# A change to a kernel

A Trainium2 kernel in raw Bass. Each change is traced through the code before it is run; then its result is given, and at the end why.

## The inputs

From the reference program:

~~~python
D_MODEL = 1024
BATCH = 1
SEQ = 512
DEPTH = 2
DEC_BATCH = 8
DEC_SEQ = 1
PAST_LEN = 512
PAGE_SIZE = 128
D_MIX = D_MODEL
ATTN_WIDTH = D_MIX // 2
CONV_CH = D_MIX - ATTN_WIDTH
HEAD_DIM = 64
N_HEADS = ATTN_WIDTH // (2 * HEAD_DIM)
N_SUB = 2 * N_HEADS
V_DIM = 2 * HEAD_DIM
ROT_DIM = HEAD_DIM // 4
ROPE_THETA = 500000.0
CONV_W = 31
CONV_BUF = CONV_W - 1
N_GROUPS = 4
EXP_PER_GROUP = 4
N_EXPERTS = N_GROUPS * EXP_PER_GROUP
TOP_K = 2
D_EXPERT = D_MODEL // 2
Q_BLOCK = 128
EPS = 1e-6
D_IN = 3 * ATTN_WIDTH + 2 * CONV_CH
kernel_name = 'hymba_diffattn_conformer_hiermoe_step'
_drawn_inputs = setup_inputs
def setup_inputs(seed: int = 0) -> dict:
    key = jax.random.key(seed)
    ks = jax.random.split(key, 32)
    f = jnp.float32
    n_pages = PAST_LEN // PAGE_SIZE
    n_phys = (DEC_BATCH * n_pages * 5) // 4
    nrm = lambda k, shape, s: jax.random.normal(k, shape, f) * s
    perm = jax.random.permutation(ks[5], n_phys)[:DEC_BATCH * n_pages]
    return {
        'x_prompt': nrm(ks[0], (BATCH, SEQ, D_MODEL), 1.0),
        'x_sample': nrm(ks[1], (DEC_BATCH, DEC_SEQ, D_MODEL), 1.0),
        'cache_k': nrm(ks[2], (DEPTH, n_phys, PAGE_SIZE, N_SUB, HEAD_DIM), 1.0),
        'cache_v': nrm(ks[3], (DEPTH, n_phys, PAGE_SIZE, N_HEADS, V_DIM), 1.0),
        'state_conv': nrm(ks[4], (DEPTH, DEC_BATCH, CONV_BUF, CONV_CH), 0.5),
        'page_table': perm.reshape(DEC_BATCH, n_pages).astype(jnp.int32),
        'norm1_g': 1.0 + nrm(ks[6], (DEPTH, D_MODEL), 0.02),
        'w_in': nrm(ks[7], (DEPTH, D_MODEL, D_IN), D_MODEL ** -0.5),
        'q_norm_g': 1.0 + nrm(ks[8], (DEPTH, HEAD_DIM), 0.02),
        'k_norm_g': 1.0 + nrm(ks[9], (DEPTH, HEAD_DIM), 0.02),
        'lam_q1': nrm(ks[10], (DEPTH, HEAD_DIM), 0.1),
        'lam_k1': nrm(ks[11], (DEPTH, HEAD_DIM), 0.1),
        'lam_q2': nrm(ks[12], (DEPTH, HEAD_DIM), 0.1),
        'lam_k2': nrm(ks[13], (DEPTH, HEAD_DIM), 0.1),
        'subln_g': 1.0 + nrm(ks[14], (DEPTH, V_DIM), 0.02),
        'conv_w': nrm(ks[15], (DEPTH, CONV_W, CONV_CH), CONV_W ** -0.5),
        'conv_b': nrm(ks[16], (DEPTH, CONV_CH), 0.02),
        'conv_ln_g': 1.0 + nrm(ks[17], (DEPTH, CONV_CH), 0.02),
        'conv_ln_b': nrm(ks[18], (DEPTH, CONV_CH), 0.02),
        'w_out': nrm(ks[19], (DEPTH, D_MIX, D_MODEL), D_MIX ** -0.5),
        'norm2_g': 1.0 + nrm(ks[20], (DEPTH, D_MODEL), 0.02),
        'w_router_group': nrm(ks[21], (DEPTH, D_MODEL, N_GROUPS), D_MODEL ** -0.5),
        'w_router_expert': nrm(ks[22], (DEPTH, D_MODEL, N_EXPERTS), D_MODEL ** -0.5),
        'w_gate': nrm(ks[23], (DEPTH, N_EXPERTS, D_MODEL, D_EXPERT), D_MODEL ** -0.5),
        'w_up': nrm(ks[24], (DEPTH, N_EXPERTS, D_MODEL, D_EXPERT), D_MODEL ** -0.5),
        'w_down': nrm(ks[25], (DEPTH, N_EXPERTS, D_EXPERT, D_MODEL), D_EXPERT ** -0.5),
    }
def setup_inputs(seed=0):
    import zlib
    import numpy as np
    out = dict(_drawn_inputs(seed))
    spreads = {}
    factors = {'subln_g': 15.433,
     'conv_ln_g': 7.567,
     'conv_ln_b': 16.23,
     'q_norm_g': 4.775,
     'lam_q1': 2.728,
     'lam_k1': 3.981,
     'norm2_g': 7.205}
    for name, (base, spread) in spreads.items():
        noise = np.random.default_rng([zlib.crc32(name.encode()), seed]).standard_normal(out[name].shape)
        drawn = base * np.exp(spread * noise) if base else spread * noise
        out[name] = __import__('jax').numpy.asarray(drawn.astype(out[name].dtype))
    for name, factor in factors.items():
        out[name] = (out[name] * factor).astype(out[name].dtype)
    return out
~~~

## The kernel

This version passes the check below. Parts that the changes do not touch are left out, as marked.

~~~python
import math
from contextlib import ExitStack
import numpy as np
import concourse.bass as bass
from concourse import mybir
ALU = mybir.AluOpType
ACT = mybir.ActivationFunctionType
AX = mybir.AxisListType.X
F32 = mybir.dt.float32
BF16 = mybir.dt.bfloat16
I32 = mybir.dt.int32
U32 = mybir.dt.uint32
P = 128
D = 1024
KC = D // P
SEQ, DEC = 512, 8
TOK = SEQ + DEC
TILES = SEQ // P + 1
SAMPLE = TILES - 1
DEPTH = 2
HEADS, SUBS, HD, VD = 4, 8, 64, 128
AW = 512
# ... lines 23 to 25 left out
TAPS = 31
BUF = TAPS - 1
TAPS_STEP = 15
CH = 4
GROUPS, EPG, EXPERTS = 4, 4, 16
# ... lines 31 to 34 left out
ROT = 8
THETA = 500000.0
RSQRT_SEED = 0x5F3759DF
SLOTS = 6
# ... lines 39 to 43 left out
FIXED = 2
# ... lines 45 to 49 left out
PAY = 10
# ... lines 51 to 78 left out
    for name, width in (("ident", P), ("before", P), ("ones", P), ("causal", P), ("iota", P),
                        ("cos", TILES * ROT), ("sin", TILES * ROT), ("own_seq", DEC * SUBS),
                        ("row_seq", DEC), ("pair", DEC * HEADS), ("even", 1), ("odd", 1), ("in_seq", 4), ("fold", 32),
                        ("pad_row", 1), ("valid", TILES), ("expert_of", EXPERTS * SPILL_J),
                        ("spill_j", EXPERTS * SPILL_J), ("spill_no", MAX_SPILL),
                        ("tile_pay", TILES * 3), ("eps", 1), ("tie", EXPERTS), ("rank_at", EXPERTS), ("shift", EXPERTS), ("upper", 1), ("lower_pad", 1),
# ... lines 85 to 88 left out
def const_table():
    where, width = const_layout()
# ... lines 91 to 151 left out
def hybrid_step(nc, a, o, x_rows, xn_rows):
# ... lines 153 to 165 left out
    with ExitStack() as ctx:
        def sb(name, shape, dt=F32):
            return ctx.enter_context(nc.sbuf_tensor(name, shape, dt))
        def sem(name):
            return ctx.enter_context(nc.semaphore(name))
        x = sb("x", [P, TILES, D])
        feat = sb("feat", [P, KC, TOK])
        ring = sb("ring", [P, SLOTS, KC * AW])
        w_last = sb("w_last", [P, KC * AW])
        v_rows = sb("v_rows", [P, TILES, AW])
        qk_t = sb("qk_t", [P, 2, HEADS, AW])
        u_t = sb("u_t", [P, CH, BUF + SEQ])
        conv = sb("conv", [P, CH, TOK])
        probs = sb("probs", [P, 4, AW])
        const = sb("const", [P, const_width])
        def cs(name, rows=P):
            at, width = where[name]
            return const[0:rows, at:at + width]
        ident = cs("ident")
        ones = cs("ones")
# ... lines 186 to 191 left out
        qk_rows = ring[:, 4, 0:4 * AW].rearrange("p (b s n) -> p b s n", b=2, s=2)
        qk_sq = ring[:, 4, 4 * AW:6 * AW].rearrange("p (s n) -> p s n", s=2)
        state = qk_t[0:4 * BUF, :, :, :].rearrange("p a h n -> p (a h) n")[:, 2:4, :]
        state_w = v_rows[0:4 * BUF, 3, :]
        conv_w_rows = v_rows[0:TAPS, 1, :]
        u_last = qk_t[0:BUF, 0, 0, :]
        u_new = qk_t[0:DEC, 0, 1, :]
        qk_new = qk_t[0:DEC, 0, 2, :]
        o_rows = u_t[:, 0, BUF:]
# ... lines 201 to 207 stand in the diff
        xe = qk_flat[:, 0:2 * D].rearrange("p (s n) -> p s n", s=2)
        ye = qk_flat[:, 2 * D:4 * D].rearrange("p (s n) -> p s n", s=2)
        xe_t = probs_flat.rearrange("p (s c n) -> p s c n", s=2, n=P)
# ... lines 211 to 215 left out
        conv_flat = conv[:, :, :].rearrange("p c n -> p (c n)")
        vec_rows = probs[0:32, 2, 0:P]
        lam_vec = probs[:, 2, P:P + 4 * HD].rearrange("p (s n) -> p s n", n=HD)
# ... lines 219 to 221 left out
        head_rows = sb("head_rows", [P, 2, HD])
        lam_rows = sb("lam_rows", [P, 2])
        conv_w = sb("conv_w", [P, CH, TAPS])
        w_route = sb("w_route", [P, KC, GROUPS + EXPERTS])
        u_smp = sb("u_smp", [P, CH, DEC])
# ... lines 227 to 234 left out
        rope = ring[:, 4, 6 * AW:7 * AW].rearrange("p (s n) -> p s n", s=4)
        mx = sb("mx", [P, 2, 2])
        zs = sb("zs", [P, 2, 2])
        rz = sb("rz", [P, 2, 2, HEADS])
        sn = sb("sn", [DEC, SUBS])
        sn_x = sb("sn_x", [DEC, DEC * SUBS])
# ... lines 241 to 267 left out
        pair_bank = [ctx.enter_context(nc.psum_tensor(f"pair{i}", [P, 2, 512], F32)) for i in range(2)]
        bank = [pair_bank[i // 2][:, i % 2, :] for i in range(4)]
# ... lines 270 to 304 left out
        smp_ok = sem("smp_ok")
# ... lines 306 to 308 left out
        ut_ok = sem("ut_ok")
# ... lines 310 to 314 left out
        qk_free = sem("qk_free")
        qk_ok = sem("qk_ok")
# ... lines 317 to 319 left out
        qkt_ok = sem("qkt_ok")
# ... lines 321 to 332 left out
        dec_in = sem("dec_in")
# ... lines 334 to 345 left out
        conv_ok = sem("conv_ok")
# ... lines 347 to 350 left out
        std_ok = sem("std_ok")
# ... lines 352 to 398 left out
        order = [SAMPLE] + list(range(SAMPLE))
        rows_of = [P] * SAMPLE + [DEC]
        items = [(qt, h) for qt in range(SAMPLE) for h in range(HEADS)]
        def cols(t):
            return slice(t * P, t * P + rows_of[t])
        def halves_of(u):
            return [slice(0, HALF), slice(HALF, P)] if u in PAIRED else [slice(0, P)]
        def adds_before(l, u):
            return 16 * (1 + l * EXPERTS + places_of(u)[0])
# ... lines 408 to 413 stand in the diff
        def load_heads(eng, l):
            eng.dma_start(head_rows[:, :, :].rearrange("p s n -> p (s n)"),
                          a["heads"][l:l + 1, 0:2 * HD].to_broadcast([P, 2 * HD])).then_inc(heads_in, 16)
            eng.dma_start(lam_vec.rearrange("p s n -> p (s n)"),
                          a["heads"][l:l + 1, 2 * HD:].to_broadcast([P, 4 * HD])).then_inc(heads_in, 16)
            eng.dma_start(lam_rows[:, :], a["lam_init"][l:l + 1].to_broadcast([P, 2])).then_inc(heads_in, 16)
        def load_state(eng, l):
# ... lines 421 to 423 left out
            for j in range(4):
                eng.dma_start(state_w[j * BUF:(j + 1) * BUF, :], a["conv_w"][l, 0:BUF, :]).then_inc(state_in, 16)
# ... lines 426 to 429 left out
        def _(sp):
            def unit(weights, s, load, l):
                dst = slots[s].rearrange("p (c n) -> p c n", n=weights.shape[3])
# ... lines 433 to 450 left out
            for l in range(DEPTH):
# ... lines 452 to 475 left out
                def query(b, half):
                    sp.dma_start(q_rep[:, half, :], q_scr[bass.ds(b, 1)].to_broadcast([P, AW])).then_inc(q_in[half], 16)
# ... lines 478 to 494 left out
                sp.dma_start(w_last[:, :].rearrange("p (c n) -> p c n", n=D),
                             w_out[bass.ds(l, 1), :, 4:KC, :].rearrange("a p c n -> p (a c) n")).then_inc(last_in, 16)
# ... lines 497 to 555 left out
            sp.dma_start(o["y_prompt"].rearrange("b s d -> (b s) d"), x_rows[0:SEQ, :]).then_inc(final_out, 16)
            sp.dma_start(o["y_sample"].rearrange("b s d -> (b s) d"), x_rows[SEQ:TOK, :]).then_inc(final_out, 16)
# ... lines 558 to 563 left out
        def _(pe):
            def turn(dst, src, rows):
                return pe.transpose(dst, src, ident[0:rows, 0:rows])
# ... lines 567 to 570 left out
            with pe.Fori(0, DEPTH) as l:
# ... lines 572 to 591 left out
                for c in range(CH):
                    if c >= 2:
                        pe.wait_ge(u_ok, l * CH + c - 1)
# ... lines 595 to 609 left out
                pe.matmul(bank[7][0:1, 0:1], ones[:, 0:1], ones[:, 0:1], start=True, stop=True).then_inc(su_ps, 1)
# ... lines 611 to 623 left out
                def qkv(i, ks=range(KC)):
                    t = order[i]
                    if i < 2:
                        pe.wait_ge(u_ok, l * CH + 3 + i)
                    if i >= 2:
                        pe.wait_ge(qk_free, l * TILES + i - 1)
                    if i >= 1:
                        pe.wait_ge(v_ok, l * TILES + i)
                    dst = (bank[2 * (i % 2)], bank[2 * (i % 2) + 1], bank[4])
                    for k in ks:
                        for j in range(3):
                            if i == 0 and k == 0:
                                pe.wait_ge(slot_in[j], l * 16 * loads_of(j) + 16)
                            mm = pe.matmul(dst[j][rows_at(t, j), :], feat[:, k, cols(t)],
                                           ring[:, j, k * AW:(k + 1) * AW], start=(k == 0), stop=(k == KC - 1))
                            if i == TILES - 1 and k == KC - 1:
                                mm.then_inc(slot_used[j], 1)
                    if ks[-1] < KC - 1:
                        return
                    if i == TILES - 1:
                        pe.wait_ge(qkt_ok, l * SAMPLE + 2)
                        mm = pe.matmul(bank[6][0:1, 0:1], ones[:, 0:1], ones[:, 0:1], start=True, stop=True)
                    mm.then_inc(qkv_ps, 1)
                def turn_qk(i):
                    pe.wait_ge(qk_ok, l * TILES + i + 1)
                    if i >= 2:
# ... lines 650 to 659 stand in the diff
                        mm = turn(bank[6][0:DEC, c * P:(c + 1) * P], u_smp[:, c, :], P)
                    mm.then_inc(ut_ps, 1)
                qkv(0)
# ... lines 663 to 706 stand in the diff
                    pe.wait_ge(a_ok, l * 16 + n + 1)
                    if n >= 1:
                        pe.wait_ge(at_ok, l * 16 + n)
                    if n == 0:
                        pe.wait_ge(v_ok, l * TILES + TILES)
                    for c in range(qt + 1):
                        mm = turn(bank[4][:, c * P:(c + 1) * P], probs[:, 2 * (n % 2), c * P:(c + 1) * P], P)
                    mm.then_inc(at_ps, 1)
                def values(n):
                    qt, h = items[n]
# ... lines 717 to 722 stand in the diff
                    mm.then_inc(pv_ps, 1)
                def turn_o(qt):
                    pe.wait_ge(o_ok, l * 2 * SAMPLE + 2 * qt + 2)
                    if qt >= 1:
                        pe.wait_ge(ot_ok, l * SAMPLE + qt)
                    else:
                        pe.wait_ge(dec_m, l + 1)
                    for h in range(HEADS):
                        mm = turn(bank[7][:, h * P:(h + 1) * P], o_rows[:, h * P:(h + 1) * P], P)
                    mm.then_inc(ot_ps, 1)
# ... lines 733 to 738 stand in the diff
                    pe.matmul(bank[7][0:DEC * SUBS, 0:1], sn_x[:, :], ones[0:DEC, 0:1], start=True, stop=True)\
                        .then_inc(dec_s, 1)
                def sampled_weights():
# ... lines 742 to 747 left out
                def sampled_new_values():
                    pe.wait_ge(dec_ok, l + 1)
                    pe.sem_inc(tick, 1)
                    pe.matmul(bank[5][0:DEC * HEADS, :], a_new, v_rows[0:DEC, SAMPLE, :], start=True, stop=False)
                def sampled_values(b):
                    for j in range(PAGES):
                        slot = (b % 2) * PAGES + j
                        pe.wait_ge(page_in[slot], l * 128 + (b // 2) * 16 + 80)
                        mm = pe.matmul(bank[5][32 * j:32 * j + DEC * HEADS, :], a_wide[:, b, j, :], pages[:, slot, :],
                                       start=(b == 0 and j > 0), stop=(b == DEC - 1))
                    mm.then_inc(v_used, 1)
                scores(0)
                scores(1)
# ... lines 761 to 767 stand in the diff
                        turn_o(n // 4 - 1)
                    if n == 5:
                        sampled_scores()
# ... lines 771 to 778 left out
                pe.matmul(bank[2][0:1, 0:1], ones[:, 0:1], ones[:, 0:1], start=True, stop=True).then_inc(dec_o, 1)
# ... lines 780 to 786 left out
                def sampled_norms():
                    pe.wait_ge(dec_q, l + 1)
                    pe.matmul(bank[5][:, 0:32], ones, o_dec[:, 1, :], start=True, stop=True).then_inc(dec_r, 1)
# ... lines 790 to 842 left out
                width = TILES * EXPERTS
# ... lines 844 to 982 left out
        def _(act):
# ... lines 984 to 991 left out
            with act.Fori(0, DEPTH) as l:
# ... lines 993 to 1014 left out
                for c in range(CH):
                    act.wait_ge(u_ps, l * CH + c + 1)
                    if c >= 2:
                        act.wait_ge(u_ok, l * CH + c - 1)
                    act.activation(sig_rows[:, c % 2, :], bank[2 * (c % 2) + 1][:, :], ACT.Sigmoid).then_inc(sig_ok, 1)
                act.wait_ge(su_ps, l * 2 + 1)
                for half in range(2):
                    last = act.activation(su_rows[:, half, :], bank[5 + half][:, :], ACT.Copy)
                last.then_inc(su_ok, 1)
# ... lines 1024 to 1027 left out
                def rows_of_u():
                    act.wait_ge(ut_ps, l + 1)
                    act.activation(u_last, bank[5][0:BUF, :], ACT.Copy)
                    act.activation(u_new, bank[6][0:DEC, :], ACT.Copy).then_inc(ut_ok, 1)
                    act.wait_ge(ut_ok, l + 1)
# ... lines 1033 to 1038 left out
                def squares(i):
                    t = order[i]
                    n = rows_of[t]
                    act.wait_ge(qkv_ps, l * TILES + i + 1)
                    act.activation(v_rows[0:n, t, :], bank[4][rows_at(t, 2), :], ACT.Copy).then_inc(v_ok, 1)
                    for j in range(2):
                        for h in range(SUBS):
                            act.activation(qk_sq[0:n, j, h * HD:(h + 1) * HD],
                                           bank[2 * (i % 2) + j][rows_at(t, j), h * HD:(h + 1) * HD], ACT.Square,
                                           accum_out=ss[0:n, SUBS * j + h:SUBS * j + h + 1])
                    act.drain()
                    if i >= 1:
                        act.wait_ge(qk_free, l * TILES + i)
                    root(rs[0:n, 0:16], ss[0:n, 0:16], 1.0 / HD, n).then_inc(qsq_ok, 1)
                    act.wait_ge(v_ok, l * TILES + i + 1)
                    dst = v_sample[at_l] if t == SAMPLE else v_prompt[at_l][:, t]
                    act.dma_start(dst.rearrange("a p n -> (a p) n"), v_rows[0:n, t, :]).then_inc(v_out, 16)
                def keys_out(i):
                    t = order[i]
                    n = rows_of[t]
                    act.wait_ge(qk_ok, l * TILES + i + 1)
                    dst = k_sample[at_l] if t == SAMPLE else k_prompt[at_l][:, t]
                    if i == 0:
                        act.dma_start(q_scr, qk_rows[0:DEC, 0, 0, :]).then_inc(q_out, 16)
                    act.dma_start(dst.rearrange("a p n -> (a p) n"), qk_rows[0:n, i % 2, 1, :]).then_inc(k_out[i % 2], 16)
                    if i >= 1:
                        act.wait_ge(qkt_ps, l * SAMPLE + i)
                        if i == 1:
# ... lines 1067 to 1073 stand in the diff
                    for g in range(PAGES):
                        for h in range(SUBS):
                            row = qk_prod[:, b % 2, g, h * HD:(h + 1) * HD]
                            act.activation(row, row, ACT.Copy, accum_out=sc_dec[:, g, b * SUBS + h:b * SUBS + h + 1])
                    act.drain().then_inc(prod_read[b % 2], 1)
                squares(0)
                keys_out(0)
                squares(1)
                rows_of_u()
                score_sums(0)
                def squares_of_conv():
                    act.wait_ge(xc_ok, l + 1)
                    for c in range(CH):
# ... lines 1087 to 1103 stand in the diff
                    act.wait_ge(max_ok, l * 16 + n + 1)
# ... lines 1105 to 1111 stand in the diff
                def weights_out(n):
                    qt, h = items[n]
                    width = (qt + 1) * P
# ... lines 1115 to 1119 left out
                    act.activation(att_t[:, n % 2, 0:width], bank[4][:, 0:width], ACT.Copy).then_inc(at_ok, 1)
                def heads_out(qt):
                    act.wait_ge(ot_ps, l * SAMPLE + qt + 1)
                    act.activation(feat[:, 0:HEADS, cols(qt)], bank[7][:, :].rearrange("p (h n) -> p h n", h=HEADS),
# ... lines 1124 to 1133 stand in the diff
                                       accum_out=small[0:DEC * SUBS, 10:11]).then_inc(dec_e, 1)
                    if n % 4 == 2 and n > 4:
                        heads_out(n // 4 - 1)
                act.wait_ge(dec_o, l + 1)
                act.wait_ge(cn_ok, l * 2 + 2)
                for c in range(CH):
                    last = act.activation(feat[:, 4 + c, :], conv[:, c, :], ACT.Silu, bias=vec[:, LB + c:LB + c + 1],
                                          scale=vec[:, LG + c:LG + c + 1])
                last.then_inc(cat_ok, 1)
                act.activation(o_wide, bank[5][:, :], ACT.Copy).then_inc(dec_w, 1)
# ... lines 1144 to 1186 left out
                with act.If(n_spill > 0):
                    with act.Fori(0, n_spill) as i:
# ... lines 1189 to 1192 left out
                        act.activation(hid_t[:, 0, :, :], bank[6][:, :].rearrange("p (c n) -> p c n", c=FC), ACT.Copy)\
                            .then_inc(sp_htok, 1)
                        act.wait_ge(sp_dn, m + 1)
                        act.activation(ye[:, 0, 0:F], bank[0][:, :], ACT.Copy, scale=gate[:, UNITS:UNITS + 1])\
                            .then_inc(sp_y, 1)
        @block.gpsimd
        def _(pool):
            pool.dma_start(x_rows[TOK:TOK + P, :], a["x_prompt"].rearrange("b s d -> (b s) d")[0:P, :])\
# ... lines 1201 to 1207 stand in the diff
                        pool.wait_ge(q_in[half], l * 64 + g * 16 + 16)
                        pool.wait_ge(prod_read[half], l * 4 + g + 1)
                        pool.tensor_tensor(
# ... lines 1211 to 1216 stand in the diff
                def gather(e):
                    b = e % 2
# ... lines 1219 to 1223 left out
                    pool.indirect_dma_start(out=xe[:, b, :], out_offset=None, in_=xn_rows[:, :],
                                            in_offset=bass.IndirectOffsetOnAxis(ap=rows_g[:, e:e + 1], axis=0),
                                            bounds_check=TOK - 1, oob_is_err=False).then_inc(xe_in[b], 16)
# ... lines 1227 to 1249 left out
                with pool.If(n_spill > 0):
                    with pool.Fori(0, n_spill) as i:
# ... lines 1252 to 1254 left out
                        pool.indirect_dma_start(
                            out=xe[:, 0, :], out_offset=None, in_=xn_rows[:, :],
                            in_offset=bass.IndirectOffsetOnAxis(ap=rows_g[:, UNITS:UNITS + 1], axis=0),
                            bounds_check=TOK - 1, oob_is_err=False).then_inc(sp_xe, 16)
# ... lines 1259 to 1267 left out
        def _(v):
            def tt(out, in0, in1, op):
                return v.tensor_tensor(out, in0, in1, op)
# ... lines 1271 to 1292 left out
            with v.Fori(0, DEPTH) as l:
                def squares_sum(t):
                    n = rows_of[t]
                    v.wait_ge(x_in[t], l * 16 + 16)
                    src = x[0:n, t, :].rearrange("p (s n) -> p s n", s=2)
# ... lines 1298 to 1332 left out
                v.tensor_tensor_reduce(out=qk_prod[:, 0, 0, 0:HD], in0=lam_vec[:, 0, :], in1=lam_vec[:, 1, :],
                                       scale=1.0, scalar=0.0, op0=ALU.mult, op1=ALU.add, accum_out=small[:, 0:1])
                v.tensor_tensor_reduce(out=qk_prod[:, 0, 1, 0:HD], in0=lam_vec[:, 2, :], in1=lam_vec[:, 3, :],
                                       scale=1.0, scalar=0.0, op0=ALU.mult, op1=ALU.add, accum_out=small[:, 1:2])
# ... lines 1337 to 1342 left out
                def glu(c):
                    v.wait_ge(sig_ok, l * CH + c + 1)
                    tt(u_t[:, c, BUF:], bank[2 * (c % 2)][:, :], sig_rows[:, c % 2, :], ALU.mult).then_inc(u_ok, 1)
                def glu_sampled():
                    v.wait_ge(su_ok, l * 2 + 2)
                    tt(u_smp[:, :, :], bank[7][:, 2 * P:2 * P + CH * DEC].rearrange("p (c n) -> p c n", c=CH),
                       sig_smp[:, :, :], ALU.mult).then_inc(smp_ok, 1)
                def convolve(c, first=0, last=(TAPS - 1) // TAPS_STEP):
                    acc = conv[:, c, 0:SEQ]
                    v.drain()
                    if first == 0:
                        v.tensor_scalar(acc, u_t[:, c, 0:SEQ], conv_w[:, c, 0:1], vec[:, CB + c:CB + c + 1],
                                        ALU.mult, ALU.add)
                        v.drain()
                    with v.Fori(first, last) as g:
                        for i in range(TAPS_STEP):
                            w = g * TAPS_STEP + (i + 1)
# ... lines 1360 to 1375 stand in the diff
                    n = rows_of[t]
                    v.wait_ge(qsq_ok, l * TILES + i + 1)
                    v.reciprocal(rs[0:n, 0:16], rs[0:n, 0:16])
                    v.drain()
                    if i == 2:
                        v.wait_ge(q_out, l * 16 + 16)
                    if i >= 2:
                        v.wait_ge(k_out[i % 2], 16 * K_OUTS[i % 2] * l + 16 * (i // 2))
                    if i >= 3:
                        v.wait_ge(qkt_ps, l * SAMPLE + i - 2)
                    for j in range(2):
                        last = tt(qk_rows[0:n, i % 2, j, :].rearrange("p (h d) -> p h d", d=HD),
# ... lines 1388 to 1417 stand in the diff
                    v.reciprocal(rs_conv, rs_conv)
                def normalise(two):
                    part = conv[:, two:two + 2, :]
                    tt(part, part, rs_conv.unsqueeze(1).to_broadcast([P, 2, TOK]), ALU.mult).then_inc(cn_ok, 1)
                def score_sums(b):
                    v.wait_ge(k_used, l * DEC + b + 1)
                    for g in range(PAGES):
                        last = v.tensor_reduce(sc_dec[:, g, b * SUBS:(b + 1) * SUBS],
                                               qk_prod[:, b % 2, g, :].rearrange("p (h d) -> p h d", d=HD), AX, ALU.add)
                    last.then_inc(prod_read[b % 2], 1)
                v.wait_ge(state_in, l * 16 * N_STATE_DMAS + 16 * N_STATE_DMAS)
                tt(state[:, :, :], state[:, :, :], state_w.unsqueeze(1).to_broadcast([4 * BUF, 2, AW]), ALU.mult)\
                    .then_inc(st_ok, 1)
                v.tensor_scalar(head_rows[:, 0, :], head_rows[:, 0, :], SCALE, None, ALU.mult)
                glu(0)
                convolve(0)
                glu(1)
                glu(2)
# ... lines 1436 to 1442 stand in the diff
                    y = conv[:, c, SEQ:TOK]
# ... lines 1444 to 1480 stand in the diff
                    width = (qt + 1) * P
                    v.wait_ge(exp_ok, l * 16 + n + 1)
                    v.reciprocal(rz[:, qt % 2, :, h], zs[:, n % 2, :])
                    v.drain()
                    v.tensor_scalar(tmp[:, 2:3], rz[:, qt % 2, 1, h:h + 1], zs[:, n % 2, 0:1], small[:, 4:5],
                                    ALU.mult, ALU.mult)
                    v.drain()
                    p0, p1 = probs[:, 2 * (n % 2), 0:width], probs[:, 2 * (n % 2) + 1, 0:width]
                    v.scalar_tensor_tensor(p0, p1, tmp[:, 2:3], p0, ALU.mult, ALU.add).then_inc(a_ok, 1)
                def finish_rows(qt):
                    o3 = o_rows.rearrange("p (h n) -> p h n", h=HEADS)
                    v.drain()
                    v.wait_ge(pv_ps, l * 16 + 4 * qt + 4)
                    if qt >= 1:
                        v.wait_ge(ot_ps, l * SAMPLE + qt)
                    tt(o3, bank[6][:, :].rearrange("p (h n) -> p h n", h=HEADS),
                       rz[:, qt % 2, 0, :].unsqueeze(2).to_broadcast([P, HEADS, P]), ALU.mult).then_inc(o_ok, 1)
# ... lines 1498 to 1503 left out
                    tt(o3, o3, rs[:, 0:4].unsqueeze(2).to_broadcast([P, HEADS, P]), ALU.mult).then_inc(o_ok, 1)
                R = DEC * SUBS
                def sampled_max():
# ... lines 1507 to 1511 left out
                    v.tensor_reduce(small[0:R, 9:10], s_dec, AX, ALU.max, negate=True).then_inc(dec_m, 1)
                def sampled_combine():
                    v.wait_ge(dec_e, l + 1)
                    v.reciprocal(small[0:R, 11:12], small[0:R, 10:11])
                    v.tensor_scalar(small[0:R, 12:13], cs("odd", R), small[0:R, 4:5], cs("even", R), ALU.mult, ALU.add)
                    v.drain()
                    tt(small[0:R, 13:14], small[0:R, 12:13], small[0:R, 11:12], ALU.mult)
                    v.tensor_scalar(c_dec[:, 32:40], cs("row_seq", R), s_dec[:, PAST:PAST + 1], None, ALU.mult)
                    v.drain()
                    v.tensor_scalar(c_dec[:, 0:32], cs("pair", R), small[0:R, 13:14], None, ALU.mult).then_inc(dec_c, 1)
                def sampled_weights_out():
                    v.wait_ge(dec_a, l + 1)
                    for b in range(DEC):
                        own = slice(b * HEADS, (b + 1) * HEADS)
                        v.tensor_copy(a_wide[:, b, :, own], bank[5][:, 0:P].rearrange("p (g n) -> p g n", g=PAGES)[:, :, own])
                    v.tensor_copy(a_new[:, :], bank[5][0:DEC, P:P + 32]).then_inc(dec_ok, 1)
                    v.memset(u_t[:, 3, 0:BUF], 0.0)
# ... lines 1529 to 1543 stand in the diff
                        sampled_combine()
                    if n == 8:
                        sampled_weights_out()
# ... lines 1547 to 1552 left out
                for h in range(HEADS):
                    v.tensor_copy(o_dec[:, 0, h * DEC:(h + 1) * DEC], bank[4][:, h * 32 + h:(h + 1) * 32:HEADS])
# ... lines 1555 to 1665 left out
                def early_rows():
# ... lines 1667 to 1670 left out
                    src = bank[1][:, 0:FIXED * PAY].rearrange("p (e c) -> p e c", c=PAY)
# ... lines 1672 to 1713 left out
                def slot_rows(src, row, g, f, at, known=0):
                    v.tensor_copy(f[:, :, 4:], src)
                    v.drain()
                    src = f[:, :, 4:]
# ... lines 1718 to 1740 left out
                for u in range(UNITS):
                    v.wait_ge(idx_ps, l * LISTS + u + 1)
                    for q, rows in zip(places_of(u), halves_of(u)):
                        wide = [P, TILES, rows.stop - rows.start]
                        last = tt(hot[:, u % 2, :, rows], cs("iota")[:, rows].unsqueeze(1).to_broadcast(wide),
                                  key_s[:, :, q:q + 1].to_broadcast(wide), ALU.is_equal)
                    last.then_inc(hot_ok, 1)
# ... lines 1748 to 1836 left out
def kernel(**inputs):
# ... lines 1838 to 1851 left out
    first = [0.8 - 0.6 * math.exp(-0.3 * i) for i in range(DEPTH)]
# ... lines 1853 to 1859 left out
~~~

## The check

Each version is built for the chip and then run in the instruction-level simulator with its race detector on. The run must end, and the outputs must be finite and agree with the reference within bounds. A version can fail by a data race, a semaphore race, a deadlock, NaN or inf, wrong values, a read of memory that it has not written, or a refusal by the build. The simulator fills memory that was never written with NaN and refuses most reads of bytes that still belong to an earlier tile.

## Change 1, to the kernel above

~~~diff
--- before.py
+++ after.py
@@ -201,7 +201,7 @@
         o_sq = u_t[:, 1, BUF:]
         probs_flat = probs[:, :, :].rearrange("p s n -> p (s n)")
         s_dec = u_t[0:DEC * SUBS, 3, 0:PAST + 1]
-        rs_conv = ring[:, 0, 0:TOK]
+        rs_conv = ring[:, 3, 0:TOK]
         sq_conv = u_t[:, :, BUF:]
         qk_flat = qk_t[:, :, :, :].rearrange("p a h n -> p (a h n)")
         q_scr = nc.dram_tensor("q_scr", (DEC, AW), F32, kind="Internal").ap()
@@ -408,6 +408,10 @@
         def rows_at(t, j):
             at = 32 * j if t == SAMPLE else 0
             return slice(at, at + rows_of[t])
+        def turned_bank(i, j):
+            return bank[7 if j and i == TILES - 1 else 5 + j]
+        def score_bank(n):
+            return pair_bank[(n + 1) % 2]
         def load_vectors(eng, l):
             eng.dma_start(vec_rows[0:29, :], a["vectors"][l]).then_inc(params_in, 16)
             eng.dma_start(conv_w_rows, a["conv_w"][l]).then_inc(params_in, 16)
@@ -650,10 +654,10 @@
                         pe.wait_ge(qkt_ok, l * SAMPLE + i - 1)
                     for j in range(2):
                         for h in range(HEADS):
-                            mm = turn(bank[5 + j][:, h * P:(h + 1) * P], qk_rows[:, i % 2, j, h * P:(h + 1) * P], P)
+                            mm = turn(turned_bank(i, j)[:, h * P:(h + 1) * P], qk_rows[:, i % 2, j, h * P:(h + 1) * P], P)
                     mm.then_inc(qkt_ps, 1)
                 def turn_u():
-                    pe.wait_ge(smp_ok, l + 1)
+                    pe.wait_ge(smp_ok, l * 2 + 2)
                     for c in range(CH):
                         turn(bank[5][0:BUF, c * P:(c + 1) * P], u_t[:, c, SEQ:SEQ + BUF], P)
                     for c in range(CH):
@@ -663,44 +667,45 @@
                 qkv(1)
                 turn_u()
                 def means():
-                    pe.wait_ge(conv_ok, l * 2 + 2)
-                    pe.wait_ge(qk_free, l * TILES + TILES - 1)
+                    pe.wait_ge(conv_ok, l + 1)
+                    pe.wait_ge(qkt_ok, l * SAMPLE + 2)
                     for c in range(CH):
-                        pe.matmul(bank[2][:, :], ones, conv[:, c, 0:SEQ], start=(c == 0), stop=(c == CH - 1))
+                        pe.matmul(bank[7][:, :], ones, conv[:, c, 0:SEQ], start=(c == 0), stop=(c == CH - 1))
                     for c in range(CH):
-                        mm = pe.matmul(bank[3][:, 0:DEC], ones, conv[:, c, SEQ:TOK], start=(c == 0), stop=(c == CH - 1))
+                        mm = pe.matmul(bank[5][:, 0:DEC], ones, conv[:, c, SEQ:TOK], start=(c == 0), stop=(c == CH - 1))
                     mm.then_inc(mean_ps, 1)
                 def variances():
                     pe.wait_ge(csq_ok, l + 1)
                     for c in range(CH):
-                        pe.matmul(bank[2][:, :], ones, sq_conv[:, c, :], start=(c == 0), stop=(c == CH - 1))
+                        pe.matmul(bank[7][:, :], ones, sq_conv[:, c, :], start=(c == 0), stop=(c == CH - 1))
                     for c in range(CH):
-                        mm = pe.matmul(bank[3][:, 0:DEC], ones, u_smp[:, c, :], start=(c == 0), stop=(c == CH - 1))
+                        mm = pe.matmul(bank[5][:, 0:DEC], ones, u_smp[:, c, :], start=(c == 0), stop=(c == CH - 1))
                     mm.then_inc(var_ps, 1)
-                for i in range(2, TILES):
-                    qkv(i)
-                    if i == 2:
-                        pe.wait_ge(ut_ok, l + 1)
-                    if i == TILES - 1:
-                        means()
-                    turn_qk(i - 1)
+                qkv(2)
+                pe.wait_ge(ut_ok, l + 1)
+                turn_qk(1)
+                qkv(3)
+                turn_qk(2)
+                qkv(4, range(KC // 2))
+                means()
+                qkv(4, range(KC // 2, KC))
                 variances()
-                turn_qk(TILES - 1)
                 def scores(n):
                     qt, h = items[n]
+                    if n == 0:
+                        pe.wait_ge(qk_free, l * TILES + TILES - 1)
+                    if h == 0 and n > 0:
+                        pe.wait_ge(qkt_ok, l * SAMPLE + qt + 1)
                     if n == 1:
-                        pe.wait_ge(std_ok, l + 1)
-                    if n == 0:
-                        pe.wait_ge(qkt_ok, l * SAMPLE + SAMPLE)
                         pe.wait_ge(qk_free, l * TILES + TILES)
                     if n >= 2:
                         pe.wait_ge(exp_ok, l * 16 + n - 1)
                     width = (qt + 1) * P
                     for j in range(2):
-                        pe.matmul(bank[2 * (n % 2) + j][:, 0:width], qk_t[64 * j:64 * j + 64, 0, h, cols(qt)],
+                        pe.matmul(score_bank(n)[:, j, 0:width], qk_t[64 * j:64 * j + 64, 0, h, cols(qt)],
                                   qk_t[64 * j:64 * j + 64, 1, h, 0:width], start=True, stop=False)
                     for j in range(2):
-                        mm = pe.matmul(bank[2 * (n % 2) + j][:, qt * P:width], ident, cs("causal"), start=False, stop=True)
+                        mm = pe.matmul(score_bank(n)[:, j, qt * P:width], ident, cs("causal"), start=False, stop=True)
                     mm.then_inc(s_ps, 1)
                 def turn_att(n):
                     qt, h = items[n]
@@ -717,6 +722,8 @@
                     pe.wait_ge(at_ok, l * 16 + n + 1)
                     if h == 0 and qt >= 1:
                         pe.wait_ge(o_ok, l * 2 * SAMPLE + 2 * qt - 1)
+                    if n == 0:
+                        pe.wait_ge(qkt_ok, l * SAMPLE + SAMPLE - 1)
                     for c in range(qt + 1):
                         mm = pe.matmul(bank[6][:, h * P:(h + 1) * P], att_t[:, n % 2, c * P:(c + 1) * P],
                                        v_rows[:, c, h * P:(h + 1) * P], start=(c == 0), stop=(c == qt))
@@ -733,6 +740,7 @@
                 def sampled_scores():
                     pe.wait_ge(dec_in, l + 1)
                     pe.wait_ge(prod_read[0], l * 4 + 5)
+                    pe.wait_ge(qkt_ok, l * SAMPLE + SAMPLE)
                     pe.sem_inc(tick, 1)
                     for g in range(PAGES):
                         turn(bank[5][0:DEC * SUBS, g * P:(g + 1) * P], sc_dec[:, g, :], P)
@@ -761,7 +769,12 @@
                 for n in range(16):
                     if n + 2 < 16:
                         scores(n + 2)
+                    if n == 0:
+                        pe.wait_ge(std_ok, l + 1)
+                        turn_qk(TILES - 2)
                     turn_att(n)
+                    if n == 1:
+                        turn_qk(TILES - 1)
                     if n >= 1:
                         values(n - 1)
                     if n % 4 == 2 and n > 4:
@@ -1067,7 +1080,7 @@
                             act.wait_ge(u_out, l * 48 + 48)
                         for j in range(2):
                             last = act.activation(qk_t[:, j, :, cols(t)],
-                                                  bank[5 + j][:, :].rearrange("p (h n) -> p h n", h=HEADS), ACT.Copy)
+                                                  turned_bank(i, j)[:, :].rearrange("p (h n) -> p h n", h=HEADS), ACT.Copy)
                         last.then_inc(qkt_ok, 1)
                 def score_sums(b):
                     act.wait_ge(k_used, l * DEC + b + 1)
@@ -1087,17 +1100,16 @@
                         act.activation(sq_conv[:, c, :], conv[:, c, 0:SEQ], ACT.Square)
                     act.activation(u_smp[:, :, :], conv[:, :, SEQ:TOK], ACT.Square).then_inc(csq_ok, 1)
                 for i in range(2, TILES):
-                    squares(i)
                     if i == TILES - 1:
                         squares_of_conv()
-                    keys_out(i - 1)
-                    if i < 4:
+                    squares(i)
+                    if i < TILES - 1:
+                        keys_out(i - 1)
                         score_sums(2 * i - 2)
                 act.wait_ge(var_ps, l + 1)
-                act.activation(rs_conv[:, 0:SEQ], bank[2][:, :], ACT.Sqrt, bias=cs("eps"), scale=1.0 / AW)
-                act.activation(rs_conv[:, SEQ:TOK], bank[3][:, 0:DEC], ACT.Sqrt, bias=cs("eps"), scale=1.0 / AW)\
+                act.activation(rs_conv[:, 0:SEQ], bank[7][:, :], ACT.Sqrt, bias=cs("eps"), scale=1.0 / AW)
+                act.activation(rs_conv[:, SEQ:TOK], bank[5][:, 0:DEC], ACT.Sqrt, bias=cs("eps"), scale=1.0 / AW)\
                     .then_inc(std_ok, 1)
-                keys_out(TILES - 1)
                 def exps(n):
                     qt, h = items[n]
                     width = (qt + 1) * P
@@ -1105,7 +1117,7 @@
                     if n >= 2:
                         act.wait_ge(at_ps, l * 16 + n - 1)
                     for j in range(2):
-                        last = act.activation(probs[:, 2 * (n % 2) + j, 0:width], bank[2 * (n % 2) + j][:, 0:width],
+                        last = act.activation(probs[:, 2 * (n % 2) + j, 0:width], score_bank(n)[:, j, 0:width],
                                               ACT.Exp, bias=mx[:, n % 2, j:j + 1],
                                               accum_out=zs[:, n % 2, j:j + 1])
                     last.then_inc(exp_ok, 1)
@@ -1124,10 +1136,13 @@
                                    ACT.Copy, scale=vec[:, SUB + 1:SUB + 2]).then_inc(ot_ok, 1)
                 exps(0)
                 exps(1)
+                keys_out(TILES - 2)
                 for n in range(16):
                     weights_out(n)
                     if n + 2 < 16:
                         exps(n + 2)
+                    if n == 1:
+                        keys_out(TILES - 1)
                     if n == 6:
                         act.wait_ge(dec_m, l + 1)
                         act.activation(s_dec, s_dec, ACT.Exp, bias=small[0:DEC * SUBS, 9:10],
@@ -1201,7 +1216,29 @@
                 .then_inc(y_add, 16)
             pool.wait_ge(start_in, 16)
             with pool.Fori(0, DEPTH) as l:
-                with pool.Fori(0, 4) as g:
+                def weigh_and_turn(i):
+                    t = order[i]
+                    n = rows_of[t]
+                    pool.wait_ge(qk_free, l * TILES + i + 1)
+                    for j in range(2):
+                        q4 = qk_rows[0:n, i % 2, j, :].rearrange("p (h d) -> p h d", d=HD)
+                        pool.tensor_tensor(q4, q4, head_rows[0:n, j:j + 1, :].to_broadcast([n, SUBS, HD]), ALU.mult)
+                    pool.drain()
+                    both = qk_rows[0:n, i % 2, :, :].rearrange("p s (h d) -> p (s h) d", d=HD)
+                    x1, x2 = both[:, :, 0:ROT], both[:, :, ROT:2 * ROT]
+                    tab = [cs(name)[0:n, t * ROT:(t + 1) * ROT].unsqueeze(1).to_broadcast([n, 16, ROT])
+                           for name in ("cos", "sin")]
+                    r = [rope[0:n, j, :].rearrange("p (h d) -> p h d", d=ROT) for j in range(4)]
+                    pool.tensor_tensor(r[0], x1, tab[0], ALU.mult)
+                    pool.tensor_tensor(r[1], x2, tab[1], ALU.mult)
+                    pool.tensor_tensor(r[2], x2, tab[0], ALU.mult)
+                    pool.tensor_tensor(r[3], x1, tab[1], ALU.mult)
+                    pool.drain()
+                    pool.tensor_tensor(x1, r[0], r[1], ALU.subtract)
+                    pool.tensor_tensor(x2, r[2], r[3], ALU.add)
+                    pool.drain().then_inc(qk_ok, 1)
+                weigh_and_turn(0)
+                for g in range(4):
                     for half in range(2):
                         for j in range(4):
                             pool.wait_ge(page_in[half * 4 + j], l * 128 + g * 16 + 16)
@@ -1211,6 +1248,7 @@
                             qk_prod[:, half, :, :], pages[:, half * 4:half * 4 + 4, :],
                             q_rep[:, half:half + 1, :].to_broadcast([P, PAGES, AW]), ALU.mult)\
                             .then_inc(k_used, 1)
+                    weigh_and_turn(g + 1)
                 pool.wait_ge(rows_out, l * 160 + 160)
                 pool.wait_ge(idx_ok, l * 2 + 1)
                 pool.sem_inc(tick, 1)
@@ -1360,16 +1398,16 @@
                             v.scalar_tensor_tensor(acc, u_t[:, c, bass.ds(w, SEQ)], conv_w[:, c, bass.ds(w, 1)], acc,
                                                    ALU.mult, ALU.add)
                             v.drain()
-                def convolve_in_bank(c, first, last):
-                    acc = bank[7][:, :]
+                def convolve_in_bank(c, acc, first, last, begun=True):
                     v.drain()
                     for w in range(first, last):
                         src = u_t[:, c, w:w + SEQ]
                         if w == 0:
                             v.tensor_scalar(acc, src, conv_w[:, c, 0:1], vec[:, CB + c:CB + c + 1], ALU.mult, ALU.add)
                         else:
+                            so_far = acc if begun or w > first else conv[:, c, 0:SEQ]
                             dst = conv[:, c, 0:SEQ] if w == TAPS - 1 else acc
-                            v.scalar_tensor_tensor(dst, src, conv_w[:, c, w:w + 1], acc, ALU.mult, ALU.add)
+                            v.scalar_tensor_tensor(dst, src, conv_w[:, c, w:w + 1], so_far, ALU.mult, ALU.add)
                         v.drain()
                 def rows_norm(i):
                     t = order[i]
@@ -1388,30 +1426,12 @@
                                   bank[2 * (i % 2) + j][rows_at(t, j), :].rearrange("p (h d) -> p h d", d=HD),
                                   rs[0:n, 8 * j:8 * j + 8].unsqueeze(2).to_broadcast([n, SUBS, HD]), ALU.mult)
                     last.then_inc(qk_free, 1)
-                    v.drain()
-                    for j in range(2):
-                        q4 = qk_rows[0:n, i % 2, j, :].rearrange("p (h d) -> p h d", d=HD)
-                        tt(q4, q4, head_rows[0:n, j:j + 1, :].to_broadcast([n, SUBS, HD]), ALU.mult)
-                    v.drain()
-                    both = qk_rows[0:n, i % 2, :, :].rearrange("p s (h d) -> p (s h) d", d=HD)
-                    x1, x2 = both[:, :, 0:ROT], both[:, :, ROT:2 * ROT]
-                    tab = [cs(name)[0:n, t * ROT:(t + 1) * ROT].unsqueeze(1).to_broadcast([n, 16, ROT])
-                           for name in ("cos", "sin")]
-                    r = [rope[0:n, j, :].rearrange("p (h d) -> p h d", d=ROT) for j in range(4)]
-                    tt(r[0], x1, tab[0], ALU.mult)
-                    tt(r[1], x2, tab[1], ALU.mult)
-                    tt(r[2], x2, tab[0], ALU.mult)
-                    tt(r[3], x1, tab[1], ALU.mult)
-                    v.drain()
-                    tt(x1, r[0], r[1], ALU.subtract)
-                    tt(x2, r[2], r[3], ALU.add)
-                    v.drain().then_inc(qk_ok, 1)
                 def centre():
                     v.wait_ge(mean_ps, l + 1)
-                    v.scalar_tensor_tensor(conv[:, :, 0:SEQ], bank[2][:, :].unsqueeze(1).to_broadcast([P, CH, SEQ]),
+                    v.scalar_tensor_tensor(conv[:, :, 0:SEQ], bank[7][:, :].unsqueeze(1).to_broadcast([P, CH, SEQ]),
                                            -1.0 / AW, conv[:, :, 0:SEQ], ALU.mult, ALU.add)
                     v.scalar_tensor_tensor(conv[:, :, SEQ:TOK],
-                                           bank[3][:, 0:DEC].unsqueeze(1).to_broadcast([P, CH, DEC]),
+                                           bank[5][:, 0:DEC].unsqueeze(1).to_broadcast([P, CH, DEC]),
                                            -1.0 / AW, conv[:, :, SEQ:TOK], ALU.mult, ALU.add).then_inc(xc_ok, 1)
                 def inverse_of_conv():
                     v.wait_ge(std_ok, l + 1)
@@ -1436,7 +1456,8 @@
                 convolve(1, 0, 1)
                 glu(3)
                 glu_sampled()
-                convolve(1, 1)
+                convolve_in_bank(1, bank[6][:, :], TAPS_STEP + 1, TAPS, begun=False)
+                v.drain().then_inc(smp_ok, 1)
                 v.drain()
                 v.wait_ge(st_ps, l + 1)
                 for c in range(CH):
@@ -1444,37 +1465,40 @@
                     v.tensor_scalar(y, u_smp[:, c, :], conv_w[:, c, BUF:TAPS], vec[:, CB + c:CB + c + 1],
                                     ALU.mult, ALU.add)
                     v.drain()
-                    last = tt(y, y, bank[7][:, c * DEC:(c + 1) * DEC], ALU.add)
-                last.then_inc(conv_ok, 1)
+                    tt(y, y, bank[7][:, c * DEC:(c + 1) * DEC], ALU.add)
                 rows_norm(0)
-                tt(qk_new, qk_rows[0:DEC, 0, 0, :], qk_rows[0:DEC, 0, 1, :], ALU.mult)
-                v.drain()
-                v.tensor_reduce(sn[:, :], qk_new.rearrange("p (h d) -> p h d", d=HD), AX, ALU.add)
-                v.drain()
-                tt(sn_x[:, :].rearrange("p (b h) -> p b h", h=SUBS),
-                   sn[:, :].unsqueeze(1).to_broadcast([DEC, DEC, SUBS]),
-                   cs("own_seq", DEC).rearrange("p (b h) -> p b h", h=SUBS), ALU.mult)
-                convolve_in_bank(2, 0, 21)
+                def new_key_scores():
+                    v.wait_ge(qk_ok, l * TILES + 1)
+                    tt(qk_new, qk_rows[0:DEC, 0, 0, :], qk_rows[0:DEC, 0, 1, :], ALU.mult)
+                    v.drain()
+                    v.tensor_reduce(sn[:, :], qk_new.rearrange("p (h d) -> p h d", d=HD), AX, ALU.add)
+                    v.drain()
+                    tt(sn_x[:, :].rearrange("p (b h) -> p b h", h=SUBS),
+                       sn[:, :].unsqueeze(1).to_broadcast([DEC, DEC, SUBS]),
+                       cs("own_seq", DEC).rearrange("p (b h) -> p b h", h=SUBS), ALU.mult)
+                convolve_in_bank(2, bank[7][:, :], 0, 16)
+                new_key_scores()
                 rows_norm(1)
                 score_sums(1)
-                convolve_in_bank(2, 21, TAPS)
-                convolve_in_bank(3, 0, 11)
+                convolve_in_bank(2, bank[7][:, :], 16, TAPS)
+                convolve_in_bank(3, bank[7][:, :], 0, 7)
                 rows_norm(2)
                 score_sums(3)
-                convolve_in_bank(3, 11, TAPS)
+                convolve_in_bank(3, bank[7][:, :], 7, TAPS)
                 v.drain().then_inc(conv_ok, 1)
+                rows_norm(3)
                 score_sums(5)
-                rows_norm(3)
                 centre()
-                rows_norm(4)
-                inverse_of_conv()
+                score_sums(6)
+                score_sums(7)
+                v.drain().then_inc(dec_in, 1)
                 def softmax_a(n):
                     qt, h = items[n]
                     width = (qt + 1) * P
                     v.wait_ge(s_ps, l * 16 + n + 1)
                     if n >= 2:
                         v.wait_ge(exp_ok, l * 16 + n - 1)
-                    v.tensor_reduce(mx[:, n % 2, :], pair_bank[n % 2][:, :, 0:width], AX, ALU.max, negate=True)\
+                    v.tensor_reduce(mx[:, n % 2, :], score_bank(n)[:, :, 0:width], AX, ALU.max, negate=True)\
                         .then_inc(max_ok, 1)
                 def softmax_b(n):
                     qt, h = items[n]
@@ -1529,15 +1553,12 @@
                 v.wait_ge(ut_ps, l + 1)
                 softmax_a(0)
                 softmax_a(1)
+                rows_norm(TILES - 1)
+                inverse_of_conv()
                 for n in range(16):
                     softmax_b(n)
                     if n + 2 < 16:
                         softmax_a(n + 2)
-                    if n == 2:
-                        score_sums(6)
-                    if n == 3:
-                        score_sums(7)
-                        v.drain().then_inc(dec_in, 1)
                     if n == 6:
                         sampled_max()
                     if n == 7:
~~~

### Trace

1. Hunks in diff order.
 - `rs_conv` moves from `ring` slot 0 to slot 3.
 - New `turned_bank` (k of i=4 goes to bank 7) and `score_bank(n)` = `pair_bank[(n + 1) % 2]`.
 - `turn_qk` uses `turned_bank`; `turn_u` waits `smp_ok` at `l * 2 + 2`.
 - PE: `means`/`variances` move to banks 7 and 5; qkv(4) is split around `means`; `scores` has new waits on `qk_free` and `qkt_ok`.
 - `values(0)` and `sampled_scores` gain `qkt_ok` waits; `turn_qk(3)` and `turn_qk(4)` move into the attention loop.
 - ACT: `turned_bank` and `score_bank` reads; `squares_of_conv` goes before `squares(4)`; `keys_out(3)` and `keys_out(4)` move later; the roots read banks 7 and 5.
 - Pool: `weigh_and_turn(i)` takes over the head weights and the rotation; the g loop is unrolled.
 - DVE: `convolve_in_bank` takes `acc` and `begun`; `rows_norm` loses the rotation; `centre` reads banks 7 and 5; channel 1 is finished in bank 6; `new_key_scores` is split off; `rows_norm(4)` and `inverse_of_conv` go after `softmax_a(1)`; `score_sums(6)` and `score_sums(7)` go earlier.

2. `rs_conv`. Writer: ACT Sqrt after `var_ps`. Reader: DVE after `std_ok`. What SP loads into slot 3, and when, stands in the left-out lines 433 to 494 and 497 to 555. This place stays open.

3. `smp_ok`. `glu_sampled` increments once, and `v.drain().then_inc(smp_ok, 1)` once more after channel 1's bank work. That is two per layer, which fits `l * 2 + 2`. Is bank 6 free when DVE writes it? ACT reads it into `su_rows` before `su_ok`, and `glu_sampled` waits `su_ok` at `l * 2 + 2`. PE next writes bank 6 in `turn_u`, behind the second `smp_ok`. Closed as far as printed; the second `su_ok` increment is left out.

4. Taps of channel 1. `convolve(1, 0, 1)` does taps 1 to 15 (after tap 0). The bank form runs w = 16..30; at w=16 `so_far` is `conv[:, 1, 0:SEQ]`, later the bank, and w=30 writes back to `conv`. Channel 2 is split at 16 and channel 3 at 7, with no tap lost. `conv_ok` now has one increment per layer, since the `last.then_inc(conv_ok, 1)` is removed, and `means` waits `l + 1`. Agrees.

5. Pool operands. `qk_rows`, `head_rows`, `rope` and `const` are all SBUF, so the Trainium skill's ban on GpSimd access to PSUM ("PSUM") is respected. Each core touches its own partitions, and every dependent pair has a `pool.drain()` between. `qk_ok` comes from the last drain, five per layer. `new_key_scores` waits `qk_ok` at 1 before reading the rotated rows. This closes.

6. Dry run of layer 0, with `TILES` = 5 and `SAMPLE` = 4.
 - `rows_norm(0)` gives `qk_free` = 1; Pool gives `qk_ok` = 1; `keys_out(0)` goes out. `rows_norm(1)` gives 2; Pool does g=0, then `weigh_and_turn(1)`.
 - ACT `score_sums(0)` and DVE `score_sums(1)` free both halves of `qk_prod`. PE qkv(2) and `turn_qk(1)` follow `ut_ok` and `qk_ok` = 2. ACT `squares(2)`, `keys_out(1)`, `score_sums(2)`.
 - DVE `rows_norm(2)` gives `qk_free` = 3; `score_sums(3)` needs g=1's products, which precede `weigh_and_turn(2)`.
 - PE qkv(3), then `turn_qk(2)` on `qk_ok` = 3; ACT `squares(3)`, `keys_out(2)` (`qkt_ok` = 2), `score_sums(4)`.
 - DVE rounds off channel 3, `conv_ok` = 1, `rows_norm(3)` gives `qk_free` = 4. No cycle so far.

7. Middle. qkv(4)'s first half needs `qk_free` 3 and `v_ok` 4, both met. `means` needs `conv_ok` 1 and `qkt_ok` 2, both met. Its banks 7 and 5 are then free: DVE is past `conv_ok`, and `turn_qk(2)`'s copy is counted. `centre` gives `xc_ok`; ACT `squares_of_conv` gives `csq_ok`, then `squares(4)` needs qkv(4)'s second half, which PE issues without waiting for `csq_ok`. The bank 6 dummy matmul has `qkt_ok` 2. So `variances` runs, ACT writes the roots and `std_ok`, and `score_sums(6)` and `score_sums(7)` pass because g=3 runs after `weigh_and_turn(3)` on `qk_free` 4. DVE reaches `v.wait_ge(ut_ps, l + 1)`, long met.

8. `scores(0)`: waits `qk_free` at 4, which is met; it writes banks 2 and 3, last read by `rows_norm(3)`. It increments `s_ps` to 1. DVE `softmax_a(0)` passes on `s_ps` 1 and gives `max_ok` 1; ACT `exps(0)` passes.

9. `scores(1)`: `score_bank(1)` is `pair_bank[0]`, banks 0 and 1, which hold qkv(4)'s q and k. It waits
 `if n == 1: pe.wait_ge(qk_free, l * TILES + TILES)`,
 which is 5 in layer 0. Who brings `qk_free` to 5? The increment is `last.then_inc(qk_free, 1)` in `rows_norm`, one per call; calls 0 to 3 have made 4. The fifth is `rows_norm(TILES - 1)`.
 Where does DVE issue it? The order is
 `softmax_a(0)`, `softmax_a(1)`, `rows_norm(TILES - 1)`, `inverse_of_conv()`.
 `softmax_a(1)` begins with `v.wait_ge(s_ps, l * 16 + n + 1)`, here 2. `s_ps` reaches 2 only by `mm.then_inc(s_ps, 1)` at the end of `scores(1)`.
 So PE in `scores(1)` waits for `rows_norm(4)`, and DVE, in program order, cannot reach `rows_norm(4)` before `scores(1)` ends.

10. Could another engine break it? Pool stands in `weigh_and_turn(4)` at `qk_free` 5, which it only waits on. ACT stands in `exps(1)` at `max_ok` 2, which `softmax_a(1)` must give. Could `qk_free` carry an extra count? Then the waits of step 6 would be off: qkv(2) waits `qk_free` at 1 for the single call `rows_norm(0)`, and Pool's `i + 1` for call i. The counting is one per call, five per layer. Nothing printed supplies the missing count. In the code before the change `rows_norm(4)` stood ahead of the softmaxes, so the same wait was harmless there.

11. Remaining places, briefly. `turn_qk(3)` in trip n=0 follows `std_ok`, which frees bank 5 of the variances. `turn_qk(4)` puts k in bank 7, whose variance was read before `std_ok`. `scores(4)` waits `qkt_ok` 2, `scores(8)` 3 and `scores(12)` 4, matching tiles 1 to 3. `keys_out(3)` after `exps(1)` precedes `weights_out(0)`, and PE gives `turn_qk(3)` before `turn_att(0)`. These would be orderly if reached.

12. Weighing. The cycle of step 9 is closed by printed lines alone and occurs in layer 0 on every schedule: PE at `qk_free` 5, DVE at `s_ps` 2. The slot 3 question of step 2 is only a possibility resting on unseen loads. The forecast is a hang at the second score block, before any output.

Verdict before the run: it deadlocks (chance of passing: 3 in 100).

### Result

The version deadlocked.

~~~text
DeadlockException: Deadlock detected!
simulate(): machine quiescent with 29 timeline(s) still parked — deadlock:
  core 0 I-2664: parked on SemWait { wait: SyncWait { sync_type: semaphore, id: 167, ant_name: Some("qk_free"), wait_mode: sem_ge_reg, wait_value: None, wait_reg: Some("PE_tmp_2305") }, receive_overhead_ns: 29 }
  core 0 I-4725: parked on SemWait { wait: SyncWait { sync_type: semaphore, id: 179, ant_name: Some("max_ok"), wait_mode: sem_ge_reg, wait_value: None, wait_reg: Some("Activation_tmp_4722") }, receive_overhead_ns: 8 }
  core 0 I-5271: parked on SemWait { wait: SyncWait { sync_type: semaphore, id: 167, ant_name: Some("qk_free"), wait_mode: sem_ge_reg, wait_value: None, wait_reg: Some("Pool_tmp_5268") }, receive_overhead_ns: 35 }
[cut]
~~~

## Trying a fix

Step 9 found it: `PE_tmp_2305` and `Pool_tmp_5268` park on `qk_free`, `Activation_tmp_4722` on `max_ok`; the message is cut before any DVE line. `rows_norm(TILES - 1)` must precede `softmax_a(1)`. Placing it after `softmax_a(0)` keeps the early first scores and the bank 0 and 1 guard.

~~~diff
--- before.py
+++ after.py
@@ -1553,7 +1553,7 @@
                 v.wait_ge(ut_ps, l + 1)
                 softmax_a(0)
-                softmax_a(1)
                 rows_norm(TILES - 1)
                 inverse_of_conv()
+                softmax_a(1)
                 for n in range(16):
                     softmax_b(n)
~~~

`rows_norm(4)` needs `qsq_ok` 5, the `k_out[0]` count 32 and `qkt_ps` 2, and `inverse_of_conv` needs `std_ok`; none depends on `scores(1)`. Then `qk_free` 5 releases PE and Pool, and `s_ps` 2 releases `softmax_a(1)`. The remaining risk is a race that the hang hid, such as a left-out load into slot 3 beside `rs_conv`, or an alias of `rope` while Pool turns the last tile. A pass is more likely. Chance of passing: 77 in 100.

The patched version passed the check.

The pass confirms the cycle and that nothing it hid fails this check; the patched version was not run on a chip. It cures the hang and keeps the early first scores. Moving `inverse_of_conv()` too adds order that the fault does not need: `softmax_a(1)` now also stands behind `std_ok`. `rows_norm(TILES - 1)` before `softmax_a(0)` would break the cycle too. The forecast's slot 3 and `rope` risks were guesses at left-out lines.

## Why change 1 failed

The deciding rule comes from the code: each engine takes its waits in program order, and two waits never end when each stands ahead of the only increment that could satisfy the other. Before the change `rows_norm(4)` stood ahead of every softmax, which protected the wait. A chip would hang too (not run); the Trainium skill's "Debugging Trainium Hangs" lists an unsatisfiable set of semaphore waits as a cause.

The trace in hindsight. Step 9 decided it, and step 10's Pool and ACT positions hold.

Step 6 is false in "PE qkv(2) and `turn_qk(1)` follow `ut_ok`": `qkv(2)` is issued before `pe.wait_ge(ut_ok, l + 1)`, and only `turn_qk(1)` follows it. The outcome does not depend on this.

Step 12's "before any output" is too broad. By then ACT has issued layer 0's `v_out` stores of `squares` and the first `k_out` stores of `keys_out`, whose targets are likely outputs; the final `y_prompt` and `y_sample` stores lie behind the hang.

Step 2 was left open on unseen loads. The patched version keeps `rs_conv` in slot 3 and passes, so the check accepts it there; the loads remain unprinted. Step 3 also rested partly on a left-out `su_ok` increment. The patched version keeps the bank and semaphore moves of steps 3 to 11 as well.

To carry over. When a producer call is moved later on one engine past a call that waits for a consumer, check whether that consumer first waits for the moved call's increment: here `rows_norm(4)` behind `softmax_a(1)`, with `scores(1)` waiting on `qk_free`.
